# A change to a kernel

A Trainium2 kernel in raw Bass for eight cores. Each change is traced through the code before it is run; then its result is given, and at the end why.

## The inputs

From the reference program:

~~~python
D_MODEL = 1024
BATCH = 4
SEQ = 8192
DEPTH = 1
MLA_HEADS = 8
MLA_Q_LORA = 256
MLA_KV_LORA = 128
MLA_NOPE = 64
MLA_ROPE = 32
MLA_V = 64
SWA_HEADS = 8
SWA_KV_HEADS = 2
SWA_HEAD_DIM = 64
WINDOW = 128
BLOCK = 128
REL_BUCKETS = 32
REL_MAX_DIST = 128
ROPE_THETA = 10000.0
EPS = 1e-6
MLA_WIDTH = MLA_HEADS * MLA_V
SWA_WIDTH = SWA_HEADS * SWA_HEAD_DIM
MIX_WIDTH = MLA_WIDTH + SWA_WIDTH
IN_SPLITS = (MLA_Q_LORA, MLA_KV_LORA, MLA_ROPE,
             SWA_HEADS * SWA_HEAD_DIM, SWA_KV_HEADS * SWA_HEAD_DIM, SWA_KV_HEADS * SWA_HEAD_DIM,
             MIX_WIDTH)
IN_WIDTH = sum(IN_SPLITS)
def setup_inputs(seed: int = 0) -> dict:
    key = jax.random.key(seed)
    ks = jax.random.split(key, 16)
    f32 = jnp.float32
    x = jax.random.normal(ks[0], (BATCH, SEQ, D_MODEL), f32)
    offset = jax.random.randint(ks[1], (BATCH, 1), 0, 1024, dtype=jnp.int32)
    positions = (offset + jnp.arange(SEQ, dtype=jnp.int32)[None, :]).astype(jnp.int32)
    norm_gain = 1.0 + 0.05 * jax.random.normal(ks[2], (DEPTH, D_MODEL), f32)
    w_in = jax.random.normal(ks[3], (DEPTH, D_MODEL, IN_WIDTH), f32) * D_MODEL ** -0.5
    q_a_norm = 1.0 + 0.05 * jax.random.normal(ks[4], (DEPTH, MLA_Q_LORA), f32)
    w_q_b = jax.random.normal(ks[5], (DEPTH, MLA_Q_LORA, MLA_HEADS * (MLA_NOPE + MLA_ROPE)), f32) * MLA_Q_LORA ** -0.5
    kv_a_norm = 1.0 + 0.05 * jax.random.normal(ks[6], (DEPTH, MLA_KV_LORA), f32)
    w_kv_b = jax.random.normal(ks[7], (DEPTH, MLA_KV_LORA, MLA_HEADS * (MLA_NOPE + MLA_V)), f32) * MLA_KV_LORA ** -0.5
    sinks = jax.random.normal(ks[8], (DEPTH, SWA_HEADS), f32)
    rel_bias = 0.5 * jax.random.normal(ks[9], (REL_BUCKETS, SWA_HEADS), f32)
    w_out = jax.random.normal(ks[10], (DEPTH, MIX_WIDTH, D_MODEL), f32) * MIX_WIDTH ** -0.5
    final_norm = 1.0 + 0.05 * jax.random.normal(ks[11], (D_MODEL,), f32)
    return {"x": x, "positions": positions, "norm_gain": norm_gain, "w_in": w_in,
            "q_a_norm": q_a_norm, "w_q_b": w_q_b, "kv_a_norm": kv_a_norm, "w_kv_b": w_kv_b,
            "sinks": sinks, "rel_bias": rel_bias, "w_out": w_out, "final_norm": final_norm}
~~~

## The kernel

This version passes the check below. Parts that the changes do not touch are left out, as marked.

~~~python
import math
from contextlib import ExitStack
import numpy as np
import concourse.bass as bass
import concourse.mybir as mybir
from concourse.bass_utils import run_bass_kernel_spmd
F32 = mybir.dt.float32
BF16 = mybir.dt.bfloat16
I32 = mybir.dt.int32
AF = mybir.ActivationFunctionType
ALU = mybir.AluOpType
D_MODEL = 1024
NKC = 8
IN_WIDTH = 2208
EPS = 1e-6
NEG = -30000.0
SBUF_BASE = 17408
SBUF_END = 229376
TWO_PI = 2.0 * math.pi
C1 = 6.28125
C2 = TWO_PI - C1
class Eng:
    def __init__(self, e):
        self.e = e
        self.passed = {}
    def wait_ge(self, sem, v):
        if v > self.passed.get(sem.name, 0):
            self.passed[sem.name] = v
            self.e.wait_ge(sem, v)
def t5_thresholds():
    n = np.arange(0, 512)
    nf = np.maximum(n, 1).astype(np.float32)
    large = 16 + (np.log(nf / np.float32(16)) / np.float32(math.log(128 / 16)) * np.float32(16)).astype(np.int32)
    large = np.minimum(large, 31)
    b = np.where(n < 16, n, large)
    return [int(np.min(n[b >= k])) for k in range(1, 32)]
def step_plan(NSL):
    NT = 2 * NSL
    out = []
    seq = [0]
    def put(t, *entry):
        seq[0] += 1
        out.append((t, seq[0], entry))
# ... lines 44 to 50 left out
    for j in range(NSL + 1):
# ... lines 52 to 84 left out
        L = sum(g[2] for g in groups)
        acc = base0
# ... lines 87 to 121 left out
RELEASE = {"ss": "rs", "kv": "kvn", "gate": "sg", "pv": "y"}
# ... lines 123 to 127 left out
    for pos, en in enumerate(plan):
        if en[0] in GROUPS:
# ... lines 130 to 143 left out
GROUPS = ("ss", "kv", "kr", "ks", "vs", "kvss", "ql", "qss", "qs", "qh", "gate", "sc", "pv", "eb")
def build(S):
    NSL = S // 1024
    NT = 2 * NSL
    TO = NSL * 512
    NB = max(1, NT // 4)
    SCALE = float((64 + 32) ** -0.5)
    nc = bass.Bass("TRN2", target_bir_lowering=False)
    def din(name, shape, dt=F32):
        return nc.dram_tensor(name, list(shape), dt, kind="ExternalInput").ap()
# ... lines 154 to 172 left out
    out_d = nc.dram_tensor("out", [TO, D_MODEL], F32, kind="ExternalOutput").ap()
    q_dram = nc.dram_tensor("q_spill", [NSL, 128, 8, 512], BF16, kind="Internal").ap()
    g_dram = nc.dram_tensor("g_spill", [NSL, 128, 8, 512], BF16, kind="Internal").ap()
    kr_dram = nc.dram_tensor("kr_spill", [32, S], BF16, kind="Internal").ap()
    tab_dram = nc.dram_tensor("tab_spill", [NT, 64, 512], F32, kind="Internal").ap()
    uid = [0]
    def SB(name, shape, dt, off):
        assert off % 32 == 0, (name, off)
        nb = int(np.prod(shape[1:])) * (2 if dt == BF16 else 4)
        assert SBUF_BASE <= off and off + nb <= SBUF_END, (name, off, nb)
        uid[0] += 1
        return nc.alloc_sbuf_tensor_at("%s_%d" % (name, uid[0]), list(shape), dt, offset=off)
    class Arena:
        def __init__(self, start, end):
            self.p = start
            self.end = end
        def get(self, name, shape, dt):
            nb = int(np.prod(shape[1:])) * (2 if dt == BF16 else 4)
            nb = (nb + 31) // 32 * 32
            t = SB(name, shape, dt, self.p)
            self.p += nb
            assert self.p <= self.end, (name, self.p, self.end)
            return t
    with ExitStack() as st:
        PSX = [st.enter_context(nc.psum_tensor("psx%d" % i, [128, 1024], F32)) for i in range(4)]
        def bank(i):
            return PSX[i // 2][:, (i % 2) * 512:(i % 2) * 512 + 512]
        def sem(name):
            return st.enter_context(nc.semaphore(name))
        ca = Arena(SBUF_BASE, SBUF_END)
        CONSTS = ca.get("consts", [128, 8], F32)
        G1 = ca.get("g1", [128, 8], F32)
        GQ = ca.get("gq", [128, 2], F32)
        GQS = ca.get("gqs", [128, 2], F32)
        GK = ca.get("gk", [128, 1], F32)
        EPSC = ca.get("eps", [128, 1], F32)
        PIH = ca.get("pih", [128, 1], F32)
        ONEC = ca.get("onec", [128, 1], F32)
        ESK = ca.get("esk", [128, 8], F32)
        VALID = ca.get("valid", [128, 1], F32)
        SS4 = ca.get("ss4", [128, 2, 4], F32)
        ONES = ca.get("ones", [128, 128], BF16)
        TRI = ca.get("tri", [128, 128], BF16)
        WKV = ca.get("wkv", [128, 1024], BF16)
        KVN = ca.get("kvn", [128, S], BF16)
        A0 = ca.p
        XT = [ca.get("xt%d" % i, [128, 8, 512], F32) for i in range(2)]
        HX = ca.get("hx", [128, 8, 512], BF16)
        SQ = ca.get("sq", [128, 8, 512], BF16)
        QST = ca.get("qst", [128, 8, 512], BF16)
        WA = ca.get("wa", [128, 8, 448], BF16)
        W2 = ca.get("w2", [128, 8, 256], BF16)
        WQ = ca.get("wq", [128, 2, 1024], BF16)
# ... lines 226 to 228 left out
        HO = [ca.get("ho%d" % i, [128, 8, 512], BF16) for i in range(2)]
        sg_off = ca.p
        SG = [ca.get("sg%d" % i, [128, 8, 512], BF16) for i in range(2)]
        IND = [SB("ind%d" % i, [96, 32, 128], BF16, sg_off + i * 8192) for i in range(2)]
        QS = [ca.get("qs%d" % i, [128, 4, 512], BF16) for i in range(2)]
        KS = [ca.get("ks%d" % i, [128, 1024], BF16) for i in range(2)]
        VS = [ca.get("vs%d" % i, [128, 8, 3, 64], BF16) for i in range(2)]
        EB = ca.get("eb", [128, 2, 8, 128], F32)
        tmp_off = ca.p
        PX = [ca.get("px%d" % i, [128, 512], F32) for i in range(2)]
        PS = [ca.get("ps%d" % i, [128, 512], BF16) for i in range(4)]
        RCS = ca.get("rcs", [128, 512], F32)
        GT = [ca.get("gt%d" % i, [128, 512], F32) for i in range(2)]
        YS = ca.get("ys", [128, 4, 128], BF16)
        RS = ca.get("rs", [128, 512], F32)
        TABO = ca.get("tabo", [128, 512], F32)
        TABX = ca.get("tabx", [128, 512], F32)
# ... lines 246 to 248 left out
        QN = ca.get("qn", [128, 2, 512], BF16)
        KRS = [ca.get("krs%d" % i, [32, 512], BF16) for i in range(2)]
        ta = Arena(tmp_off, ca.p)
        POSF = ta.get("posf", [128, 512], F32)
        ANG = ta.get("ang", [128, 512], F32)
        KI = ta.get("ki", [128, 512], I32)
        KF = ta.get("kf", [128, 512], F32)
        COS = ta.get("cos", [128, 512], F32)
        SIN = ta.get("sin", [128, 512], F32)
        POSI = SB("posi", [128, NB, 512], I32, sg_off - 8192)
        ea = Arena(ca.p, SBUF_END)
        pb_off = ea.p
        PB = ea.get("pb", [96, 256], I32)
        PBF = ea.get("pbf", [96, 256], F32)
        PQT = ea.get("pqt", [96, 128], F32)
        RBA = ea.get("rba", [96, 8], F32)
        RBB = ea.get("rbb", [96, 8], F32)
        RHI = ea.get("rhi", [96, 8], BF16)
        RMI = ea.get("rmi", [96, 8], BF16)
        RLO = ea.get("rlo", [96, 8], BF16)
        D96 = ea.get("d96", [96, 8], BF16)
        TI = ea.get("ti", [128, 128], I32)
        TF = ea.get("tf", [128, 128], F32)
        TM = [SB("tm%d" % t, [128, 128], F32, pb_off + t * 512) for t in range(2)]
        pa = Arena(A0, B0)
        KT = [pa.get("kt%d" % i, [128, S], BF16) for i in range(2)]
        VP = pa.get("vp", [128, S // 128, 3, 64], BF16)
        PT = [pa.get("pt%d" % i, [128, 2, 512], BF16) for i in range(3)]
        QR = [pa.get("qr%d" % i, [128, 2, 512], BF16) for i in range(4)]
        pb = Arena(B0, SBUF_END)
        YT = pb.get("yt", [128, 4, TO], BF16)
        WO = pb.get("wo", [128, 8, 1024], BF16)
        G = [pb.get("g%d" % i, [128, 8, 512], BF16) for i in range(2)]
        XO = [pb.get("xo%d" % i, [128, 1024], F32) for i in range(2)]
        RR = [pb.get("rr%d" % i, [128, 1024], F32) for i in range(2)]
        OB = [pb.get("ob%d" % i, [128, 1024], F32) for i in range(2)]
        FG = pb.get("fg", [128, D_MODEL], F32)
        JNK = pb.get("jnk", [128, 1024], BF16)
        RC = pb.get("rc", [128, 512], F32)
        s_cin = sem("const_loaded")
        s_const = sem("pool_const_made")
# ... lines 290 to 333 left out
        s_exp = sem("probs_made")
        s_msk = sem("probs_masked")
        s_pv = sem("pv_done")
        s_yn = sem("y_norm_step")
        s_ff = sem("filler_in_psum")
        s_fr = sem("filler_read")
        s_op = sem("out_proj_in_psum")
        s_rr = sem("residual_added")
        s_gy = sem("mla_y_gated")
        s_oss = sem("out_norm_step")
        s_ob = sem("out_block_made")
        s_out = [sem("out%d_stored" % i) for i in range(2)]
        block = st.enter_context(nc.Block())
        plan = step_plan(NSL)
        gi = {}
        for en in plan:
            if en[0] in GROUPS:
                gi[en] = len(gi)
        NG = len(gi)
# ... lines 353 to 357 left out
        for en in plan:
# ... lines 359 to 362 left out
        def bank_of(*en):
            return bank(where[en][0])
        def filled(*en):
            return gi[en] + 1
        def free_sem(*en):
            return s_free[where[en][0]]
        def freed(*en):
            return where[en][1] + 1
        slots = [(p, j, hh, s) for p in range(4) for j in range(NSL) for hh in range(2) for s in range(4 * j + 4)]
        sidx = {sl: k for k, sl in enumerate(slots)}
        NS = len(slots)
        def slot_blocks(k):
            p, j, hh, s = slots[k]
            if s < 4 * j:
                return [(2 * s, 0), (2 * s + 1, 0)], False
            g = s - 4 * j
            return [(8 * j + g, 128 * g), (8 * j + 4 + g, 128 * g)], True
        masked_before = [0]
        for k in range(NS):
            masked_before.append(masked_before[-1] + (1 if slot_blocks(k)[1] else 0))
        fill = {k: [] for k in range(-1, NS + 1)}
        for c in range(NSL):
            for p in range(4):
                ent = [("kn", p, 2 * c), ("v", p, 2 * c), ("kn", p, 2 * c + 1), ("v", p, 2 * c + 1)]
                for n, en in enumerate(ent):
                    if c == 0:
                        k = -1 if p == 0 else sidx[(p - 1, NSL - 1, 1, 6 + 2 * n)]
                    else:
                        first = sidx[(p, c - 1, 0, 0)]
                        k = first + (2 * n + 1) * 8 * c // 8
                    fill[k].append(en)
        NPC = 32 * (NSL - 1)
        cur = sidx[(3, 1, 0, 0)] + 6.0
        pace = (NS - 2 - cur) / NPC
        gy_at, on_at, ob_at = {}, {}, {}
        last_piece = {}
        for j in range(NSL - 1):
            for n in range(32):
                cur = max(cur, sidx[(3, j, 1, 4 * j + 3)] + 7.0)
                k = int(cur)
                i, hf, pc = n // 8, n // 4 % 2, n % 4
                if n == 0:
                    gy_at[k - 3] = j
                fill[k].append(("op", j, i, hf, pc))
                if n % 8 == 7:
                    last_piece[4 * j + i] = k
                    on_at.setdefault(min(k + 1, NS), []).append(4 * j + i)
                    ob_at.setdefault(min(k + 3, NS), []).append(4 * j + i)
                cur += pace
        for n in range(32):
            fill[NS].append(("op", NSL - 1, n // 8, n // 4 % 2, n % 4))
        ff, of = {}, {}
        for k in range(-1, NS + 1):
            for en in fill[k]:
                if en[0] != "op":
                    ff[en] = len(ff)
                elif en[:4] not in of:
                    of[en[:4]] = len(of)
        def op_bank(en):
            if en[1] < NSL - 1:
                return 6
            return (6, 7, 0, 1, 2, 3)[(2 * en[2] + en[3]) % 6]
        def built(p, kb):
            return max(ff[("kn", p, kb // 4)], ff[("v", p, kb // 4)]) + 1
        def op_read(b, hf):
            return of[("op", b // 4, b % 4, hf)] + 1
        NOB = 4 * NSL
        def sync_prog(e):
# ... lines 431 to 443 left out
            def store_tables(b):
                q.wait_ge(s_sin, 2 * b + 2)
                for g in range(4):
                    e.dma_start(out=tab_dram[4 * b + g, 0:32, :], in_=COS[32 * g:32 * g + 32, :]).then_inc(s_tabst[b], 16)
                    e.dma_start(out=tab_dram[4 * b + g, 32:64, :], in_=SIN[32 * g:32 * g + 32, :]).then_inc(s_tabst[b], 16)
            def load_table(n):
                q.wait_ge(s_tabst[n // 4], 128)
                if n % 2 == 0:
                    if n >= 2:
                        q.wait_ge(free_sem("qh", n // 2 - 1, 7), freed("qh", n // 2 - 1, 7))
                        q.wait_ge(free_sem("kr", n - 2), freed("kr", n - 2))
                    e.dma_start(out=TABO[64:128, :], in_=tab_dram[n]).then_inc(s_tabo, 16)
                else:
                    if n >= 2:
                        q.wait_ge(free_sem("kr", n - 2), freed("kr", n - 2))
                    e.dma_start(out=TABX[64:128, :], in_=tab_dram[n]).then_inc(s_tabx, 16)
# ... lines 460 to 462 left out
            for en in plan:
# ... lines 464 to 482 left out
                elif k == "y" and en[2] == 3 and en[3] == 1:
# ... lines 484 to 487 left out
                    if j == NSL - 2:
                        q.wait_ge(s_h, 8 * NT)
                        for i in range(2):
                            q.wait_ge(s_krd[i], 16 * NSL)
# ... lines 492 to 496 left out
                        q.wait_ge(s_fill, filled("qh", NSL - 1, 7))
                        q.wait_ge(s_fill, filled("ks", NT - 1))
                        q.wait_ge(s_fill, filled("vs", NT - 1))
                        for m in range(min(4, NSL)):
                            e.dma_start(out=QR[m][:], in_=q_dram[m, :, 0:2, :]).then_inc(s_ql[m], 16)
# ... lines 502 to 505 left out
            for i in range(2):
                q.wait_ge(s_gd[i], 16 * (NSL // 2))
            e.dma_start(out=FG[:], in_=fg_in.partition_broadcast(128)).then_inc(s_fgl, 16)
            events = []
            for m in range(min(4, NSL), 4 * NSL):
                pm, jm = (m - 4) // NSL, (m - 4) % NSL
                events.append((sidx[(pm, jm, 1, 4 * jm + 3)], 0, "q", m))
            for j in range(NSL):
                events.append((-1 if j < 2 else last_piece[4 * (j - 2) + 3], 1, "g", j))
            for b in range(NOB):
                events.append((-1 if b < 2 else last_piece.get(b - 2, NS) + 0.5 + 0.1 * (b - 2 if b - 2 >= NOB - 4 else 0), 2, "x", b))
                at = [k for k in ob_at if b in ob_at[k]]
                events.append((at[0] if at else NS + 0.55 + 0.1 * b, 3, "o", b))
            events.sort()
            for (_, _, kind, n) in events:
                if kind == "q":
                    pn, jn = n // NSL, n % NSL
                    pm, jm = (n - 4) // NSL, (n - 4) % NSL
                    q.wait_ge(s_qk, sidx[(pm, jm, 1, 4 * jm + 3)] + 1)
                    e.dma_start(out=QR[n % 4][:], in_=q_dram[jn, :, 2 * pn:2 * pn + 2, :]).then_inc(s_ql[n % 4], 16)
                elif kind == "g":
                    if n >= 2:
                        q.wait_ge(s_op, op_read(4 * (n - 2) + 3, 1))
                    e.dma_start(out=G[n % 2][:], in_=g_dram[n]).then_inc(s_gl[n % 2], 16)
                elif kind == "x":
                    if n >= 2:
                        q.wait_ge(s_rr, op_read(n - 2, 1))
                    e.dma_start(out=XO[n % 2][:], in_=x_own[n * 128:(n + 1) * 128, :]).then_inc(s_xo[n % 2], 16)
                else:
                    q.wait_ge(s_ob, n + 1)
                    e.dma_start(out=out_d[n * 128:(n + 1) * 128, :], in_=OB[n % 2][:]).then_inc(s_out[n % 2], 16)
            for k in range(2):
                q.wait_ge(s_out[k], 16 * NOB // 2)
        def pe_prog(e):
            q = Eng(e)
            q.wait_ge(s_const, 1)
            def proj(en, n, W, lo, H):
                for kc in range(NKC):
                    q.wait_ge(s_h, hidx[("h", n, kc)] + 1)
                    m = e.matmul(bank_of(*en), lhsT=W[:, kc, lo:lo + 128], rhs=H[:, kc, :], start=(kc == 0), stop=(kc == NKC - 1))
                return m
            for en in plan:
# ... lines 548 to 551 left out
                if k in ("kv", "kr", "ks", "vs"):
                    n = en[1]
                    H = HO[n // 2 % 2] if n % 2 == 0 else HX
# ... lines 555 to 618 left out
            def filler(en):
                if en[0] != "op":
                    b = bank(6 + ff[en] % 2) if en[1] < 3 else bank(7)
                    q.wait_ge(s_fr, ff[en] - (1 if en[1] < 3 else 0))
                if en[0] == "kn":
                    p, t = en[1], en[2]
# ... lines 625 to 633 left out
                else:
                    j, i, hf, pc = en[1:]
                    q.wait_ge(s_gy, j + 1)
                    q.wait_ge(s_wo, 16)
                    b = bank(op_bank(en))
                    if j < NSL - 1:
                        q.wait_ge(s_rr, of[en[:4]])
                        q.wait_ge(s_fr, ff[("v", 2, NT - 1)] + 1)
                    else:
                        q.wait_ge(s_exp, NS)
                        q.wait_ge(s_fr, len(ff))
                        q.wait_ge(s_rr, of[en[:4]] - (5 if 2 * i + hf >= 6 else 2 * i + hf))
                    for kc in (2 * pc, 2 * pc + 1):
                        m = e.matmul(b, lhsT=G[j % 2][:, kc, i * 128:(i + 1) * 128], rhs=WO[:, kc, hf * 512:(hf + 1) * 512],
                                     start=(kc == 0), stop=(kc == NKC - 1))
                    if pc == 3:
                        m.then_inc(s_op, 1)
            def scores(k):
                p, j, hh, s = slots[k]
                m_ = NSL * p + j
                if k >= 2:
                    q.wait_ge(s_exp, k - 1)
                q.wait_ge(s_ql[m_ % 4], 16 * (m_ // 4 + 1))
                q.wait_ge(s_krl[0 if j == 0 else 1], 64)
                blocks, diag = slot_blocks(k)
                for t, (kb, c0) in enumerate(blocks):
                    q.wait_ge(s_fr, built(p, kb))
                    m = e.matmul(PSX[k % 2][:, t * 512:t * 512 + 512 - c0], lhsT=KT[hh][:, kb * 128:(kb + 1) * 128], rhs=QR[m_ % 4][:, hh, c0:512],
                                 start=True, stop=True)
# ... lines 663 to 667 left out
            for k in range(NS):
                p, j, hh, s = slots[k]
                if k + 2 < NS:
                    scores(k + 2)
                a = (NSL * p + j) * 2 + hh
                blocks, diag = slot_blocks(k)
                acc = bank(4 + a % 2)
                if s == 0 and a >= 2:
                    q.wait_ge(s_yn, 2 * (a - 1))
                q.wait_ge(s_vp1, 2)
                for n, t in enumerate((1, 0)):
                    kb, c0 = blocks[t]
                    q.wait_ge(s_exp, k + 1)
                    if diag and t == 0:
                        q.wait_ge(s_msk, masked_before[k] + 1)
                    m = e.matmul(acc[:, c0:512], lhsT=VP[:, kb, hh:hh + 2, :], rhs=PT[k % 3][:, t, 0:512 - c0], start=(s == 0 and n == 0),
                                 stop=(s == 4 * j + 3 and n == 1))
                m.then_inc(s_pv, 1)
                for en in fill[k]:
                    filler(en)
            for en in fill[NS]:
                filler(en)
        def act_prog(e):
            q = Eng(e)
            def sins(b):
                q.wait_ge(s_rope, 13 * b + 12)
                if b >= 1:
                    q.wait_ge(s_tabst[b - 1], 128)
                e.activation(out=SIN[:], in_=ANG[:], func=AF.Sin, scale=CONSTS[:, 1:2]).then_inc(s_sin, 1)
                q.wait_ge(s_rope, 13 * b + 13)
                e.activation(out=COS[:], in_=KF[:], func=AF.Sin, scale=-1.0, bias=PIH[:, 0:1]).then_inc(s_sin, 1)
            q.wait_ge(s_cin, 16 * 13)
            q.wait_ge(s_const, 1)
            sins(0)
            e.activation(out=ESK[:], in_=ESK[:], func=AF.Exp).then_inc(s_esk, 1)
            e.activation(out=GQS[:], in_=GQ[:], func=AF.Copy, scale=SCALE).then_inc(s_gqs, 1)
            for en in plan:
                k = en[0]
                if k == "sq":
                    n, i = en[1], en[2]
                    q.wait_ge(s_x[n % 2], 16 * (n // 2 + 1))
                    if n >= 1:
                        q.wait_ge(s_fill, filled("ss", n - 1))
                    e.activation(out=SQ[:, 2 * i:2 * i + 2, :], in_=XT[n % 2][:, 2 * i:2 * i + 2, :], func=AF.Square).then_inc(s_sq, 1)
                elif k == "rs":
                    n = en[1]
                    q.wait_ge(s_fill, filled("ss", n))
                    if n >= 1:
                        q.wait_ge(s_h, 8 * n)
                    e.activation(out=RS[:], in_=bank_of("ss", n), func=AF.Ln, bias=EPSC[:, 0:1], scale=1.0 / D_MODEL).then_inc(free_sem("ss", n), 1)
                    q.wait_ge(free_sem("ss", n), freed("ss", n))
                    e.activation(out=RS[:], in_=RS[:], func=AF.Exp, scale=-0.5).then_inc(s_rs, 1)
                elif k == "rope":
                    sins(en[1])
# ... lines 722 to 729 left out
                elif k in ("kvss", "qss"):
# ... lines 731 to 737 left out
                    q.wait_ge(free_sem(*en), freed(*en))
                    e.activation(out=RS2[:], in_=RS2[:], func=AF.Exp, scale=-0.5).then_inc(s_rs2, 1)
                elif k == "qs":
                    j, u = en[1], en[2]
                    q.wait_ge(s_fill, filled(*en))
                    if j >= 2:
                        q.wait_ge(s_fill, filled("sc", j - 2, 3, 1, 1))
                    e.activation(out=QS[j % 2][:, u, :], in_=bank_of(*en), func=AF.Copy, scale=0.125).then_inc(free_sem(*en), 1)
                elif k == "gate":
                    j, gt = en[1], en[2]
# ... lines 748 to 755 left out
                    T = GT[c % 2]
                    e.activation(out=T[:], in_=bank_of(*en), func=AF.Exp, scale=-1.0).then_inc(s_gact, 1)
                    q.wait_ge(s_gact, 3 * c + 1)
                    e.activation(out=T[:], in_=T[:], func=AF.Ln, bias=ONEC[:, 0:1]).then_inc(s_gact, 1)
                    q.wait_ge(s_gact, 3 * c + 2)
                    e.activation(out=T[:], in_=T[:], func=AF.Exp, scale=-1.0).then_inc(s_gact, 1)
                elif k == "sc":
                    j, i, g, t = en[1:]
# ... lines 764 to 767 left out
                    else:
                        for b in range(NB):
                            q.wait_ge(s_tabst[b], 128)
                    e.activation(out=PX[c % 2][:], in_=bank_of(*en), func=AF.Exp).then_inc(free_sem(*en), 1)
                elif k == "yr":
                    j, i, g = en[1:]
                    c = 8 * j + 2 * i + g
                    r = slice(64, 128) if g == 0 else slice(0, 64)
                    q.wait_ge(s_srow, c + 1)
                    e.activation(out=RCS[r, :], in_=RCS[r, :], func=AF.Ln).then_inc(s_srln, 1)
                    q.wait_ge(s_srln, c + 1)
                    e.activation(out=RCS[r, :], in_=RCS[r, :], func=AF.Exp, scale=-1.0).then_inc(s_srec, 1)
                elif k == "eb":
                    b = en[1]
                    t, q0 = b // 4, (b % 4) * 32
                    q.wait_ge(s_fill, filled(*en))
                    e.activation(out=EB[:, t, :, q0:q0 + 32].rearrange("p h q -> p q h"), in_=bank_of(*en)[:, 0:256].rearrange("p (q h) -> p q h", h=8),
                                 func=AF.Exp).then_inc(free_sem(*en), 1)
            def out_norm(b):
                q.wait_ge(s_rr, op_read(b, 1))
                r = b % 2
                if b >= 2:
                    q.wait_ge(s_ob, b - 1)
                if b >= 1:
                    q.wait_ge(s_oss, 3 * b)
                e.activation(out=JNK[:], in_=RR[r][:], func=AF.Square, accum_out=SS4[:, r, 0:1]).then_inc(s_oss, 1)
                q.wait_ge(s_oss, 3 * b + 1)
                e.activation(out=SS4[:, r, 1:2], in_=SS4[:, r, 0:1], func=AF.Ln, bias=EPSC[:, 0:1], scale=1.0 / D_MODEL).then_inc(s_oss, 1)
                q.wait_ge(s_oss, 3 * b + 2)
                e.activation(out=SS4[:, r, 2:3], in_=SS4[:, r, 1:2], func=AF.Exp, scale=-0.5).then_inc(s_oss, 1)
            q.wait_ge(s_fill, max(filled("qh", NSL - 1, 7), filled("vs", NT - 1), filled("ql", NSL - 1, 1)))
            for k in range(NS):
                p, j, hh, s = slots[k]
                blocks, diag = slot_blocks(k)
                w = 512 - blocks[0][1]
                q.wait_ge(s_qk, k + 1)
                if k >= 3:
                    q.wait_ge(s_pv, k - 2)
                e.activation(out=PT[k % 3][:, :, 0:w], in_=PSX[k % 2][:].rearrange("p (a b) -> p a b", a=2)[:, :, 0:w], func=AF.Exp).then_inc(s_exp, 1)
                for b in on_at.get(k, []):
                    out_norm(b)
            for b in on_at.get(NS, []):
                out_norm(b)
            for i in range(4):
                out_norm(NOB - 4 + i)
        def dve_prog(e):
            q = Eng(e)
            def rope(b):
                n = 13 * b
                if b == 0:
                    q.wait_ge(s_posi, 64 * NB)
                    q.wait_ge(s_cin, 16 * 13)
                else:
                    q.wait_ge(s_sin, 2 * b)
                e.tensor_copy(out=POSF[:], in_=POSI[:, b, :]).then_inc(s_rope, 1)
                q.wait_ge(s_rope, n + 1)
                e.tensor_scalar(out=ANG[:], in0=POSF[:], scalar1=CONSTS[:, 0:1], scalar2=None, op0=ALU.mult).then_inc(s_rope, 1)
                q.wait_ge(s_rope, n + 2)
                e.tensor_scalar(out=KI[:], in0=ANG[:], scalar1=1.0 / TWO_PI, scalar2=None, op0=ALU.mult).then_inc(s_rope, 1)
                q.wait_ge(s_rope, n + 3)
                e.tensor_copy(out=KF[:], in_=KI[:]).then_inc(s_rope, 1)
                q.wait_ge(s_rope, n + 4)
                e.scalar_tensor_tensor(out=ANG[:], in0=KF[:], scalar=-C1, in1=ANG[:], op0=ALU.mult, op1=ALU.add).then_inc(s_rope, 1)
                q.wait_ge(s_rope, n + 5)
                e.scalar_tensor_tensor(out=ANG[:], in0=KF[:], scalar=-C2, in1=ANG[:], op0=ALU.mult, op1=ALU.add).then_inc(s_rope, 1)
                q.wait_ge(s_rope, n + 6)
                e.tensor_scalar(out=KF[:], in0=ANG[:], scalar1=math.pi, scalar2=-TWO_PI, op0=ALU.is_gt, op1=ALU.mult).then_inc(s_rope, 1)
                q.wait_ge(s_rope, n + 7)
                e.tensor_tensor(out=ANG[:], in0=ANG[:], in1=KF[:], op=ALU.add).then_inc(s_rope, 1)
                q.wait_ge(s_rope, n + 8)
                e.tensor_scalar(out=KF[:], in0=ANG[:], scalar1=-math.pi, scalar2=TWO_PI, op0=ALU.is_lt, op1=ALU.mult).then_inc(s_rope, 1)
                q.wait_ge(s_rope, n + 9)
                e.tensor_tensor(out=ANG[:], in0=ANG[:], in1=KF[:], op=ALU.add).then_inc(s_rope, 1)
                q.wait_ge(s_rope, n + 10)
                e.tensor_scalar(out=ANG[:], in0=ANG[:], scalar1=3.14159, scalar2=-3.14159, op0=ALU.min, op1=ALU.max).then_inc(s_rope, 1)
                q.wait_ge(s_rope, n + 11)
                e.tensor_scalar(out=KF[:], in0=ANG[:], scalar1=-1.0, scalar2=None, op0=ALU.mult).then_inc(s_rope, 1)
                q.wait_ge(s_rope, n + 12)
                e.tensor_tensor(out=KF[:], in0=KF[:], in1=ANG[:], op=ALU.max).then_inc(s_rope, 1)
            rope(0)
            e.memset(TABO[0:64, :], 1.0)
            for en in plan:
                k = en[0]
                if k == "h":
# ... lines 852 to 854 left out
                    if n % 2 == 0:
                        H = HO[n // 2 % 2]
# ... lines 857 to 859 left out
                    else:
                        H = HX
# ... lines 862 to 867 left out
                elif k == "kr":
                    n = en[1]
                    q.wait_ge(s_fill, filled(*en))
                    if n % 2 == 0:
                        T = TABO
                        q.wait_ge(s_tabo, 16 * (n // 2 + 1))
                    else:
                        T = TABX
# ... lines 876 to 951 left out
                elif k == "y":
# ... lines 953 to 960 left out
                    e.tensor_tensor(out=YS[ro, :, :], in0=bank_of(*pe_)[ro, :].rearrange("p (a b) -> p a b", a=4),
                                    in1=RCS[r, :].rearrange("p (a b) -> p a b", a=4), op=ALU.mult).then_inc(free_sem(*pe_), 1)
                    if g == 1:
                        for gg in range(2):
# ... lines 965 to 967 left out
                        y = SG[j % 2][:, 4:8, i * 128:(i + 1) * 128]
                        e.tensor_tensor(out=y, in0=y, in1=YS[:], op=ALU.mult).then_inc(s_yg, 1)
            q.wait_ge(s_fill, NG)
            for i in range(2):
                q.wait_ge(s_gd[i], 16 * (NSL // 2))
            q.wait_ge(s_qd, 16 * NSL)
            q.wait_ge(s_h, 8 * NT)
            def read_filler(en):
                if en[0] != "op":
                    f = ff[en]
                    b = bank(6 + f % 2) if en[1] < 3 else bank(7)
                if en[0] == "kn":
                    t = en[2]
                    q.wait_ge(s_ff, f + 1)
                    e.tensor_copy(out=KT[0][0:64, t * 512:(t + 1) * 512], in_=b[0:64, :])
                    e.tensor_copy(out=KT[1][0:64, t * 512:(t + 1) * 512], in_=b[64:128, :]).then_inc(s_fr, 1)
                elif en[0] == "v":
                    t = en[2]
                    q.wait_ge(s_ff, f + 1)
                    e.tensor_copy(out=VP[:, 4 * t:4 * t + 4, 0::2, :], in_=b.rearrange("p (w g d) -> p w g d", w=4, g=2)).then_inc(s_fr, 1)
                else:
                    j, i, hf, pc = en[1:]
                    if pc < 3:
                        return
                    ob = 4 * j + i
                    q.wait_ge(s_xo[ob % 2], 16 * (ob // 2 + 1))
                    q.wait_ge(s_op, of[en[:4]] + 1)
                    if ob >= 2:
                        q.wait_ge(s_ob, ob - 1)
                    e.tensor_tensor(out=RR[ob % 2][:, hf * 512:(hf + 1) * 512], in0=bank(op_bank(en)), in1=XO[ob % 2][:, hf * 512:(hf + 1) * 512],
                                    op=ALU.add).then_inc(s_rr, 1)
            def out_block(b):
                q.wait_ge(s_oss, 3 * b + 3)
                q.wait_ge(s_fgl, 16)
                if b >= 2:
                    q.wait_ge(s_out[b % 2], 16 * (b // 2))
                e.scalar_tensor_tensor(out=OB[b % 2][:], in0=RR[b % 2][:], scalar=SS4[:, b % 2, 2:3], in1=FG[:], op0=ALU.mult, op1=ALU.mult).then_inc(s_ob, 1)
            def gate_y(j):
                q.wait_ge(s_gl[j % 2], 16 * (j // 2 + 1))
                q.wait_ge(s_yn, 2 * ((NSL * 3 + j) * 2 + 2))
                e.tensor_tensor(out=G[j % 2][:, 0:4, :], in0=G[j % 2][:, 0:4, :], in1=YT[:, :, j * 512:(j + 1) * 512], op=ALU.mult).then_inc(s_gy, 1)
            for en in fill[-1]:
                read_filler(en)
            for k in range(NS):
                p, j, hh, s = slots[k]
                a = (NSL * p + j) * 2 + hh
                diag = slot_blocks(k)[1]
                if diag:
                    q.wait_ge(s_exp, k + 1)
                    e.tensor_tensor(out=PT[k % 3][:, 0, 0:128], in0=PT[k % 3][:, 0, 0:128], in1=TRI[:], op=ALU.mult).then_inc(s_msk, 1)
                if k in gy_at:
                    gate_y(gy_at[k])
                for en in fill[k]:
                    read_filler(en)
                for b in ob_at.get(k, []):
                    out_block(b)
                if s == 4 * j + 3:
                    acc = bank(4 + a % 2)
                    vr = slice(64 * hh, 64 * hh + 64)
                    sr = slice(64 - 64 * hh, 128 - 64 * hh)
                    q.wait_ge(s_pv, k + 1)
                    q.wait_ge(s_yn, 2 * a)
                    e.reciprocal(out=RC[sr, :], in_=acc[sr, :]).then_inc(s_yn, 1)
                    q.wait_ge(s_yn, 2 * a + 1)
                    e.tensor_tensor(out=YT[vr, p, j * 512:(j + 1) * 512], in0=acc[vr, :], in1=RC[sr, :], op=ALU.mult).then_inc(s_yn, 1)
            for b in ob_at.get(NS, []):
                out_block(b)
            gate_y(NSL - 1)
            for n, en in enumerate(fill[NS]):
                read_filler(en)
                if n % 8 == 7 and n >= 15:
                    out_block(NOB - 4 + n // 8 - 1)
            out_block(NOB - 1)
        def pool_prog(e):
            q = Eng(e)
            e.dma_start(out=WA[:].rearrange("p k c -> p (k c)"), in_=wa_in).then_inc(s_wa, 16)
            e.memset(EPSC[:], EPS)
            e.memset(PIH[:], math.pi / 2)
# ... lines 1046 to 1086 left out
            q.wait_ge(s_const, 14)
            e.tensor_scalar(out=TRI[:], in0=TF[:], scalar1=0.0, scalar2=None, op0=ALU.is_ge).then_inc(s_const, 1)
            e.tensor_scalar(out=TM[0][:], in0=TF[:], scalar1=0.0, scalar2=None, op0=ALU.is_lt).then_inc(s_const, 1)
            e.tensor_scalar(out=TM[1][:], in0=TF[:], scalar1=0.0, scalar2=None, op0=ALU.is_ge).then_inc(s_const, 1)
            q.wait_ge(s_const, 17)
            for t in range(2):
                for b in range(4 * t, 4 * t + 4):
                    q.wait_ge(free_sem("eb", b), freed("eb", b))
                e.tensor_tensor(out=EB[:, t, :, :], in0=EB[:, t, :, :], in1=TM[t][:].unsqueeze(1).to_broadcast([128, 8, 128]), op=ALU.mult).then_inc(s_ebm, 1)
            q.wait_ge(s_ebm, 2)
            for b in range(NB):
                q.wait_ge(s_tabst[b], 128)
            for en in plan:
                if en[0] == "sc":
# ... lines 1101 to 1106 left out
                    e.tensor_tensor(out=PS[c % 4][:], in0=PX[c % 2][:], in1=EB[:, t, 4 * g:4 * g + 4, :].rearrange("p a b -> p (a b)"),
                                    op=ALU.mult).then_inc(s_pp, 1)
            q.wait_ge(s_qd, 16 * NSL)
            q.wait_ge(s_fill, max(filled("vs", NT - 1), filled("ks", NT - 1), filled("ss", NT - 1)))
            e.memset(VP[:, :, 1, :], 1.0).then_inc(s_vp1, 1)
            q.wait_ge(s_vp1, 1)
            e.tensor_scalar(out=VP[:, 4, 1, :], in0=ONES[:, 0:64], scalar1=VALID[:, 0:1], scalar2=None, op0=ALU.mult).then_inc(s_vp1, 1)
            q.wait_ge(s_fill, NG)
            for i in range(2):
                q.wait_ge(s_gd[i], 16 * (NSL // 2))
            for b in range(8):
                q.wait_ge(s_free[b], uses[b])
            e.dma_start(out=WO[:].rearrange("p k c -> p (k c)"), in_=wo_in).then_inc(s_wo, 16)
        block.tensor(pe_prog)
        block.scalar(act_prog)
        block.vector(dve_prog)
        block.gpsimd(pool_prog)
        block.sync(sync_prog)
    return nc
def token_blocks(j, p):
    own = [8 * j + 2 * i + p for i in range(4)]
    oth = [8 * j + 2 * i - 1 + p for i in range(4)]
    return own + oth
def prep_inputs(inputs, B, S):
    NSL = S // 1024
    NT = S // 512
# ... lines 1133 to 1135 left out
    def kmajor(w):
        k = w.shape[0] // 128
        return np.ascontiguousarray(w.reshape(k, 128, w.shape[1]).transpose(1, 0, 2).reshape(128, k * w.shape[1]))
# ... lines 1139 to 1169 left out
    consts[0:96, 2] = np.tile(thr, 3)
# ... lines 1171 to 1193 left out
def assemble(results, B, S):
    NSL = S // 1024
    out = np.zeros((B, S, D_MODEL), np.float32)
    for c in range(2 * B):
        b, p = c // 2, c % 2
        oc = np.asarray(results[c]["out"])
        for j in range(NSL):
            for i in range(4):
                blk = 8 * j + 2 * i + p
                r = j * 512 + i * 128
                out[b, blk * 128:(blk + 1) * 128] = oc[r:r + 128]
    return out
def run(inputs, B, S):
    nc = build(S)
    in_maps = prep_inputs(inputs, B, S)
    res = run_bass_kernel_spmd(nc, in_maps, core_ids=list(range(2 * B)))
    return assemble(res.results, B, S)
def kernel(**inputs):
    return run(inputs, 4, 8192)
~~~

## The check

Each version is built for the chip and then run in the instruction-level simulator with its race detector on. The run must end, and the outputs must be finite and agree with the reference within bounds. A version can fail by a data race, a semaphore race, a deadlock, NaN or inf, wrong values, a read of memory that it has not written, or a refusal by the build. The simulator fills memory that was never written with NaN and refuses most reads of bytes that still belong to an earlier tile.

## Change 1, to the kernel above

~~~diff
--- before.py
+++ after.py
@@ -210,7 +210,7 @@
         ONEC = ca.get("onec", [128, 1], F32)
         ESK = ca.get("esk", [128, 8], F32)
         VALID = ca.get("valid", [128, 1], F32)
-        SS4 = ca.get("ss4", [128, 2, 4], F32)
+        SS4 = ca.get("ss4", [128, 2, 3, 2], F32)
         ONES = ca.get("ones", [128, 128], BF16)
         TRI = ca.get("tri", [128, 128], BF16)
         WKV = ca.get("wkv", [128, 1024], BF16)
@@ -280,7 +280,7 @@
         WO = pb.get("wo", [128, 8, 1024], BF16)
         G = [pb.get("g%d" % i, [128, 8, 512], BF16) for i in range(2)]
         XO = [pb.get("xo%d" % i, [128, 1024], F32) for i in range(2)]
-        RR = [pb.get("rr%d" % i, [128, 1024], F32) for i in range(2)]
+        RR = [pb.get("rr%d" % i, [128, 1024], F32) for i in range(4)]
         OB = [pb.get("ob%d" % i, [128, 1024], F32) for i in range(2)]
         FG = pb.get("fg", [128, D_MODEL], F32)
         JNK = pb.get("jnk", [128, 1024], BF16)
@@ -340,6 +340,7 @@
         s_op = sem("out_proj_in_psum")
         s_rr = sem("residual_added")
         s_gy = sem("mla_y_gated")
+        s_osq = sem("out_sum_sq_made")
         s_oss = sem("out_norm_step")
         s_ob = sem("out_block_made")
         s_out = [sem("out%d_stored" % i) for i in range(2)]
@@ -385,7 +386,11 @@
             for p in range(4):
                 ent = [("kn", p, 2 * c), ("v", p, 2 * c), ("kn", p, 2 * c + 1), ("v", p, 2 * c + 1)]
                 for n, en in enumerate(ent):
-                    if c == 0:
+                    if p == 3 and c <= NSL - 3:
+                        k = sidx[(2, NSL - 1, 1, 6 + 4 * c + n)]
+                    elif p == 3:
+                        k = sidx[(3, 0, 0, 0)] + 4 * (c - NSL + 2) + n
+                    elif c == 0:
                         k = -1 if p == 0 else sidx[(p - 1, NSL - 1, 1, 6 + 2 * n)]
                     else:
                         first = sidx[(p, c - 1, 0, 0)]
@@ -406,8 +411,9 @@
                 fill[k].append(("op", j, i, hf, pc))
                 if n % 8 == 7:
                     last_piece[4 * j + i] = k
-                    on_at.setdefault(min(k + 1, NS), []).append(4 * j + i)
-                    ob_at.setdefault(min(k + 3, NS), []).append(4 * j + i)
+                    if i % 2 == 1:
+                        on_at.setdefault(min(k + 2, NS), []).append(2 * j + i // 2)
+                        ob_at.setdefault(min(k + 4, NS), []).extend([4 * j + i - 1, 4 * j + i])
                 cur += pace
         for n in range(32):
             fill[NS].append(("op", NSL - 1, n // 8, n // 4 % 2, n % 4))
@@ -420,7 +426,7 @@
                     of[en[:4]] = len(of)
         def op_bank(en):
             if en[1] < NSL - 1:
-                return 6
+                return 6 + en[3]
             return (6, 7, 0, 1, 2, 3)[(2 * en[2] + en[3]) % 6]
         def built(p, kb):
             return max(ff[("kn", p, kb // 4)], ff[("v", p, kb // 4)]) + 1
@@ -637,12 +643,12 @@
                     q.wait_ge(s_wo, 16)
                     b = bank(op_bank(en))
                     if j < NSL - 1:
-                        q.wait_ge(s_rr, of[en[:4]])
-                        q.wait_ge(s_fr, ff[("v", 2, NT - 1)] + 1)
+                        q.wait_ge(s_rr, of[en[:4]] - 1)
+                        q.wait_ge(s_fr, len(ff))
                     else:
                         q.wait_ge(s_exp, NS)
                         q.wait_ge(s_fr, len(ff))
-                        q.wait_ge(s_rr, of[en[:4]] - (5 if 2 * i + hf >= 6 else 2 * i + hf))
+                        q.wait_ge(s_rr, of[en[:4]] - (5 if 2 * i + hf >= 6 else max(2 * i + hf, 1)))
                     for kc in (2 * pc, 2 * pc + 1):
                         m = e.matmul(b, lhsT=G[j % 2][:, kc, i * 128:(i + 1) * 128], rhs=WO[:, kc, hf * 512:(hf + 1) * 512],
                                      start=(kc == 0), stop=(kc == NKC - 1))
@@ -673,7 +679,7 @@
                 blocks, diag = slot_blocks(k)
                 acc = bank(4 + a % 2)
                 if s == 0 and a >= 2:
-                    q.wait_ge(s_yn, 2 * (a - 1))
+                    q.wait_ge(s_yn, 4 * (a - 1))
                 q.wait_ge(s_vp1, 2)
                 for n, t in enumerate((1, 0)):
                     kb, c0 = blocks[t]
@@ -783,18 +789,14 @@
                     q.wait_ge(s_fill, filled(*en))
                     e.activation(out=EB[:, t, :, q0:q0 + 32].rearrange("p h q -> p q h"), in_=bank_of(*en)[:, 0:256].rearrange("p (q h) -> p q h", h=8),
                                  func=AF.Exp).then_inc(free_sem(*en), 1)
-            def out_norm(b):
-                q.wait_ge(s_rr, op_read(b, 1))
-                r = b % 2
-                if b >= 2:
-                    q.wait_ge(s_ob, b - 1)
-                if b >= 1:
-                    q.wait_ge(s_oss, 3 * b)
-                e.activation(out=JNK[:], in_=RR[r][:], func=AF.Square, accum_out=SS4[:, r, 0:1]).then_inc(s_oss, 1)
-                q.wait_ge(s_oss, 3 * b + 1)
-                e.activation(out=SS4[:, r, 1:2], in_=SS4[:, r, 0:1], func=AF.Ln, bias=EPSC[:, 0:1], scale=1.0 / D_MODEL).then_inc(s_oss, 1)
-                q.wait_ge(s_oss, 3 * b + 2)
-                e.activation(out=SS4[:, r, 2:3], in_=SS4[:, r, 1:2], func=AF.Exp, scale=-0.5).then_inc(s_oss, 1)
+            def out_norm(m):
+                r = m % 2
+                q.wait_ge(s_osq, 2 * m + 2)
+                if m >= 2:
+                    q.wait_ge(s_ob, 2 * m - 2)
+                e.activation(out=SS4[:, r, 1, :], in_=SS4[:, r, 0, :], func=AF.Ln, bias=EPSC[:, 0:1], scale=1.0 / D_MODEL).then_inc(s_oss, 1)
+                q.wait_ge(s_oss, 2 * m + 1)
+                e.activation(out=SS4[:, r, 2, :], in_=SS4[:, r, 1, :], func=AF.Exp, scale=-0.5).then_inc(s_oss, 1)
             q.wait_ge(s_fill, max(filled("qh", NSL - 1, 7), filled("vs", NT - 1), filled("ql", NSL - 1, 1)))
             for k in range(NS):
                 p, j, hh, s = slots[k]
@@ -808,8 +810,8 @@
                     out_norm(b)
             for b in on_at.get(NS, []):
                 out_norm(b)
-            for i in range(4):
-                out_norm(NOB - 4 + i)
+            for i in range(2):
+                out_norm(NOB // 2 - 2 + i)
         def dve_prog(e):
             q = Eng(e)
             def rope(b):
@@ -992,29 +994,45 @@
                     ob = 4 * j + i
                     q.wait_ge(s_xo[ob % 2], 16 * (ob // 2 + 1))
                     q.wait_ge(s_op, of[en[:4]] + 1)
-                    if ob >= 2:
-                        q.wait_ge(s_ob, ob - 1)
-                    e.tensor_tensor(out=RR[ob % 2][:, hf * 512:(hf + 1) * 512], in0=bank(op_bank(en)), in1=XO[ob % 2][:, hf * 512:(hf + 1) * 512],
+                    if ob >= 4:
+                        q.wait_ge(s_ob, ob - 3)
+                    R = RR[ob % 4]
+                    e.tensor_tensor(out=R[:, hf * 512:(hf + 1) * 512], in0=bank(op_bank(en)), in1=XO[ob % 2][:, hf * 512:(hf + 1) * 512],
                                     op=ALU.add).then_inc(s_rr, 1)
+                    if hf == 1:
+                        q.wait_ge(s_rr, of[en[:4]] + 1)
+                        if ob >= 1:
+                            q.wait_ge(s_osq, ob)
+                        if ob >= 4:
+                            q.wait_ge(s_oss, 2 * (ob // 2 - 2) + 2)
+                        e.scalar_tensor_tensor(out=JNK[:], in0=R[:], scalar=1.0, in1=R[:], op0=ALU.mult, op1=ALU.mult,
+                                               accum_out=SS4[:, ob // 2 % 2, 0, ob % 2:ob % 2 + 1]).then_inc(s_osq, 1)
             def out_block(b):
-                q.wait_ge(s_oss, 3 * b + 3)
+                q.wait_ge(s_oss, 2 * (b // 2) + 2)
                 q.wait_ge(s_fgl, 16)
                 if b >= 2:
                     q.wait_ge(s_out[b % 2], 16 * (b // 2))
-                e.scalar_tensor_tensor(out=OB[b % 2][:], in0=RR[b % 2][:], scalar=SS4[:, b % 2, 2:3], in1=FG[:], op0=ALU.mult, op1=ALU.mult).then_inc(s_ob, 1)
+                e.scalar_tensor_tensor(out=OB[b % 2][:], in0=RR[b % 4][:], scalar=SS4[:, b // 2 % 2, 2, b % 2:b % 2 + 1], in1=FG[:], op0=ALU.mult, op1=ALU.mult).then_inc(s_ob, 1)
             def gate_y(j):
                 q.wait_ge(s_gl[j % 2], 16 * (j // 2 + 1))
-                q.wait_ge(s_yn, 2 * ((NSL * 3 + j) * 2 + 2))
+                q.wait_ge(s_yn, 4 * ((NSL * 3 + j) * 2 + 2))
                 e.tensor_tensor(out=G[j % 2][:, 0:4, :], in0=G[j % 2][:, 0:4, :], in1=YT[:, :, j * 512:(j + 1) * 512], op=ALU.mult).then_inc(s_gy, 1)
+            def norm_half(k, n):
+                p, j, hh, s = slots[k]
+                a = (NSL * p + j) * 2 + hh
+                acc = bank(4 + a % 2)
+                vr = slice(64 * hh, 64 * hh + 64)
+                sr = slice(64 - 64 * hh, 128 - 64 * hh)
+                cl = slice(256 * n, 256 * n + 256)
+                q.wait_ge(s_pv, k + 1)
+                q.wait_ge(s_yn, 4 * a + 2 * n)
+                e.reciprocal(out=RC[sr, cl], in_=acc[sr, cl]).then_inc(s_yn, 1)
+                q.wait_ge(s_yn, 4 * a + 2 * n + 1)
+                e.tensor_tensor(out=YT[vr, p, j * 512 + 256 * n:j * 512 + 256 * n + 256], in0=acc[vr, cl], in1=RC[sr, cl], op=ALU.mult).then_inc(s_yn, 1)
             for en in fill[-1]:
                 read_filler(en)
             for k in range(NS):
                 p, j, hh, s = slots[k]
-                a = (NSL * p + j) * 2 + hh
-                diag = slot_blocks(k)[1]
-                if diag:
-                    q.wait_ge(s_exp, k + 1)
-                    e.tensor_tensor(out=PT[k % 3][:, 0, 0:128], in0=PT[k % 3][:, 0, 0:128], in1=TRI[:], op=ALU.mult).then_inc(s_msk, 1)
                 if k in gy_at:
                     gate_y(gy_at[k])
                 for en in fill[k]:
@@ -1022,21 +1040,19 @@
                 for b in ob_at.get(k, []):
                     out_block(b)
                 if s == 4 * j + 3:
-                    acc = bank(4 + a % 2)
-                    vr = slice(64 * hh, 64 * hh + 64)
-                    sr = slice(64 - 64 * hh, 128 - 64 * hh)
-                    q.wait_ge(s_pv, k + 1)
-                    q.wait_ge(s_yn, 2 * a)
-                    e.reciprocal(out=RC[sr, :], in_=acc[sr, :]).then_inc(s_yn, 1)
-                    q.wait_ge(s_yn, 2 * a + 1)
-                    e.tensor_tensor(out=YT[vr, p, j * 512:(j + 1) * 512], in0=acc[vr, :], in1=RC[sr, :], op=ALU.mult).then_inc(s_yn, 1)
+                    norm_half(k, 0)
+                if k >= 1 and slots[k - 1][3] == 4 * slots[k - 1][1] + 3:
+                    norm_half(k - 1, 1)
+            norm_half(NS - 1, 1)
             for b in ob_at.get(NS, []):
                 out_block(b)
             gate_y(NSL - 1)
             for n, en in enumerate(fill[NS]):
                 read_filler(en)
-                if n % 8 == 7 and n >= 15:
-                    out_block(NOB - 4 + n // 8 - 1)
+                if n == 31:
+                    out_block(NOB - 4)
+                    out_block(NOB - 3)
+            out_block(NOB - 2)
             out_block(NOB - 1)
         def pool_prog(e):
             q = Eng(e)
@@ -1117,6 +1133,10 @@
             for b in range(8):
                 q.wait_ge(s_free[b], uses[b])
             e.dma_start(out=WO[:].rearrange("p k c -> p (k c)"), in_=wo_in).then_inc(s_wo, 16)
+            for k in range(NS):
+                if slot_blocks(k)[1]:
+                    q.wait_ge(s_exp, k + 1)
+                    e.tensor_tensor(out=PT[k % 3][:, 0, 0:128], in0=PT[k % 3][:, 0, 0:128], in1=TRI[:], op=ALU.mult).then_inc(s_msk, 1)
         block.tensor(pe_prog)
         block.scalar(act_prog)
         block.vector(dve_prog)
~~~

### Trace

1. The diff in order.
 - `SS4` becomes [128, 2, 3, 2] F32, 48 bytes in place of 32, so 64 after rounding.
 - `RR` goes from 2 to 4 buffers of 4096 bytes.
 - New semaphore `s_osq`.
 - `fill`: the p = 3 `kn`/`v` entries move to new slots.
 - `on_at`/`ob_at`: one entry per pair of blocks, at k + 2 and k + 4.
 - `op_bank` returns 6 + hf for j < NSL - 1; the PE waits on `s_rr` and `s_fr` shift.
 - `s_yn` counts 4 per accumulator.
 - `out_norm(m)` on ScalarE handles two blocks; the square sum moves to VectorE with `accum_out`.
 - `out_block` reads `RR[b % 4]`; normalisation is split in `norm_half`.
 - The tail issues `out_block(NOB - 4)` and `out_block(NOB - 3)` at n == 31, then the last two.
 - The mask multiply moves to GpSimd.

 `sync_prog` is not altered.

2. Space. With S = 8192, TO is 4096. The `pb` arena in bytes: YT 32768, WO 16384, G 16384, XO 8192, RR 16384, OB 8192, FG 4096, JNK 2048, RC 2048, total 106496. B0 must be at most 229376 - 106496 = 122880. The printed `ca` entries from 17408 through `WQ` end at 109440, but the line that defines B0 is left out, so the total cannot be formed. Nothing printed shows an overflow.

3. Do the p = 3 fillers overwrite keys still in use? NSL = 8. For c = 0, n = 0..3 the slots are (2, 7, 1, 6..9). `kn` t = 0 replaces key blocks 0..3, which p = 2, hh = 1 reads in slots s = 0 and 1. At s = 6 PE has already issued `scores(k + 2)`, s = 8. For c = 5, s = 26..29 replaces blocks 40..47, read in s = 20..23. For c = 6 and 7 the slots are (3, 0, 0, 0) + 0..7, after all of p = 2. VectorE writes after `s_ff`, which a later matmul raises, and the Trainium skill's TensorE page says that matmuls complete in program order. The old keys and values have been read by then.

4. Are the new keys there in time? `scores` waits `q.wait_ge(s_fr, built(p, kb))`. For p = 3, j = 0 it needs t = 0 and 1, produced more than twenty slots earlier. Blocks 48 and up are first needed at j = 6. No cycle arises here.

5. Banks of the output projection. `of` = 8j + 2i + hf for these groups, so banks 6 and 7 alternate. The wait `of[en[:4]] - 1` requires group of - 2, the last user of that bank, to be read. `s_fr >= len(ff)` covers the filler use of both banks; the first op is at sidx(3, 1, 0, 0) + 6, after the last filler at sidx(3, 0, 0, 0) + 7. In the last j: of = 56 in bank 6 waits 55, covering group 54; of = 57 in bank 7 waits 56, covering group 55; of = 62 back in bank 6 waits 57, covering group 56; of = 63 waits 58. Banks 0 to 3 wait `s_exp >= NS`. Closed by those counts.

6. `norm_half`. For a = 0 the `s_yn` values are 1 and 2 for half 0, 3 and 4 for half 1. PE waits 4(a - 1), both halves of a - 2. `gate_y(7)` waits 4 * 64 = 256, all 64 accumulators. The second half is issued one slot later, and every accumulator has at least four slots, so half 1 precedes the next accumulator's half 0.

7. Masks on GpSimd. The operands PT and TRI are in SBUF, legal there. GpSimd waits `s_exp >= k + 1` and increments `s_msk`; PE waits `masked_before[k] + 1` before t = 0, and ScalarE rewrites `PT[k % 3]` after `s_pv`. GpSimd gets there after phase A waits only, with `s_vp1` raised on the way. Ordered.

8. The norm chain. Block ob adds into `RR[ob % 4]` after `s_ob >= ob - 3`, that is after `out_block(ob - 4)`. `s_osq` rises once per block; `out_norm(m)` waits 2m + 2, and raises `s_oss` to 2m + 2; `out_block(b)` waits 2(b // 2) + 2. The SS4 column rewrite waits `s_oss` 2(ob // 2 - 2) + 2, after its earlier reader, and ScalarE waits `s_ob >= 2m - 2` before rewriting the scale. Counts agree.

9. The tail against the SP queue. Is there a store that SP must finish before a load that VectorE needs first? NOB = 32. Blocks 28..31 never enter `ob_at` or `last_piece`, since that loop covers j < NSL - 1. Store key: `NS + 0.55 + 0.1 * b`, giving 28: NS + 3.35; 29: NS + 3.45. Load key: `last_piece.get(b - 2, NS) + 0.5 + 0.1 * (b - 2 ...)`; for b = 30, b - 2 = 28 gives NS + 3.3; for b = 31, b - 2 = 29 gives NS + 3.4. After `events.sort()` the end of the list is: load 30, store 28, load 31, store 29, store 30, store 31.

10. SP at store 28 executes `q.wait_ge(s_ob, n + 1)`, s_ob >= 29, before it can issue load 31. `s_ob` reaches 29 only through `out_block(28)`. In the old tail that call came at n = 15, before block 31. In the new tail it is inside `if n == 31:`, after `read_filler(en)` of every entry of `fill[NS]`.

11. VectorE at n = 27 reads ("op", 7, 3, 0, 3), ob = 31, and executes `q.wait_ge(s_xo[ob % 2], 16 * (ob // 2 + 1))`, s_xo[1] >= 256. Odd blocks 1, 3, ..., 31 are sixteen loads of 16 each, so 256 needs load 31. Loads through 29 give only 240. Therefore VectorE waits for load 31, SP holds load 31 behind store 28, and store 28 waits for `out_block(28)`, four entries later on VectorE.

12. Could another queue issue load 31 or raise `s_ob`? The printed `XO` load is only in the SP event loop, and `s_ob` is raised only in `out_block`. Each engine's program runs its waits in order, so nothing breaks the cycle.

13. Does anything earlier in the run stop similarly? Earlier stores have key K + 4 for their pair, and x loads have last_piece + 0.5. A load sorted behind a store is needed by an add at a later VectorE slot than that store's `out_block`, so those do not cycle.

14. Weighing. Banks, keys, masks and scales close on their counts, and no unordered access was found. The tail cycle of steps 9 to 11 depends on fixed program order alone and so occurs on every schedule. The forecast is a hang near the end, after store 27, with SP waiting on `s_ob` 29 and VectorE on `s_xo[1]` 256.

Verdict before the run: it deadlocks (chance of passing: 3 in 100).

### Result

The version deadlocked.

~~~text
DeadlockException: Deadlock detected!
simulate(): machine quiescent with 5 timeline(s) still parked — deadlock:
  Core 0: DVE waits for SP, SP waits for DVE.
  Core 0: DVE is stuck at I-18185 (EventSemaphore, just before kernel.py:1000): xo1_loaded (Sem162) is 240 and must be >= 256. SP I-19782 (DMACopy, kernel.py:539) would add 16, but comes 3 instructions after I-19779, where SP is stuck.
  Core 0: SP is stuck at I-19779 (EventSemaphore, just before kernel.py:542): out_block_made (Sem176) is 28 and must be >= 29. DVE I-18196 (TensorScalarPtr, kernel.py:1015) would add 1, but comes 11 instructions after I-18185, where DVE is stuck; 3 more instructions would add to it.
  Core 0: PL is stuck at I-19805 (EventSemaphore, just after kernel.py:1139): barrier_Pool_Activation_PE_DVE_SP_gather (Sem96) is 1 and must be >= 4. ACT I-19796 (Drain, just after kernel.py:799) would add 1, but comes 6 instructions after I-15723, where ACT is stuck; 2 more instructions would add to it.
  Core 0: PE is stuck at I-19799 (EventSemaphore, just after kernel.py:653): barrier_Pool_Activation_PE_DVE_SP_release (Sem97) is 0 and must be >= 1. PL I-19806 (EventSemaphore) would add 4, but comes 1 instruction after I-19805, where PL is stuck.
  Core 0: ACT is stuck at I-15723 (EventSemaphore, just before kernel.py:797): out_sum_sq_made (Sem174) is 31 and must be >= 32. DVE I-18193 (TensorScalarPtr, kernel.py:1008) would add 1, but comes 8 instructions after I-18185, where DVE is stuck.
~~~

## Trying a fix

Steps 9 to 11 found this fault: SP holds load 31 behind store 28, stuck with `out_block_made` 28 of 29; DVE needs load 31, stuck with `xo1_loaded` 240 of 256. Load 31 waits only for block 29's adds, so its key must sort before store 28's.

~~~diff
--- before.py
+++ after.py
@@ -522,5 +522,5 @@
                 events.append((-1 if b < 2 else last_piece.get(b - 2, NS) + 0.5 + 0.1 * (b - 2 if b - 2 >= NOB - 4 else 0), 2, "x", b))
                 at = [k for k in ob_at if b in ob_at[k]]
-                events.append((at[0] if at else NS + 0.55 + 0.1 * b, 3, "o", b))
+                events.append((at[0] if at else NS + 0.65 + 0.1 * b, 3, "o", b))
             events.sort()
             for (_, _, kind, n) in events:
~~~

Store 28 moves to NS + 3.45, behind load 31 at NS + 3.4. Load 31 then needs `s_rr` 60, reached at n = 15 without any tail store. `out_block(30)` needs store 28 and `out_block(31)` store 29, both still earlier in the queue. Buffers and counts stay as they were. The remaining risk is in the final values, above all the new VectorE square sum with `accum_out`, which the hang left unchecked. Chance of passing: 88 in 100.

The patched version passed the check.

The run confirms that the new order ends the hang and that the final values, the forecast's open doubt, are within bounds; the patched version was not run on a chip. The patch cures the fault, and the code shows nothing given up: load 31's wait is met at n = 15, before `out_block(28)`. "must sort before store 28's" is too strong: by the code, calling `out_block(28)` between n = 15 and n = 27 would also serve, untested.

## Why change 1 failed

The rule comes from the code, and the message confirms it: no engine passes an unmet wait, so a store in SP's list whose wait is unmet holds back every load behind it. The kernel before the change had the same keys, but ran `out_block(28)` at n = 15, before block 31. A chip would hang too; the Trainium skill's page on debugging hangs names unsatisfiable semaphore waits as a cause.

The trace in hindsight. The forecast was right. Step 11 decided it, on the keys of step 9 and the wait of step 10, and all three hold. Step 2 could not form the space total because the line setting B0 is left out; the build completed, so that doubt is settled. Step 7 rests partly on GpSimd lines that are left out. Its ordering, and the banks, keys and scales of steps 3 to 6 and 8, sit in lines that the patch leaves alone, and the patched version passed the simulator; that says nothing about the chip.

To carry over. When a change moves a block's output step later on a compute engine, or reorders the in-order DMA list, check one against the other: a store that waits for that step must not stand ahead of a load that the same engine needs before reaching it. Blocks with an order of their own, here the last four, need their own check.
